# A change to a kernel

A Trainium2 kernel in raw Bass. Each change is traced through the code before it is run; then its result is given, and at the end why.

## The inputs

From the reference program:

~~~python
D_MODEL = 1024
BATCH = 1
SEQ = 1024
DEPTH = 1
MIX_WIDTH = D_MODEL
ATTN_HEAD_DIM = 64
ATTN_WIDTH = MIX_WIDTH // 2
ATTN_HEADS = ATTN_WIDTH // ATTN_HEAD_DIM
ATTN_KV_HEADS = ATTN_HEADS // 4
ATTN_KV_WIDTH = ATTN_KV_HEADS * ATTN_HEAD_DIM
WINDOW = 128
ATTN_BLOCK = 128
HGRN_KEY_DIM = 128
HGRN_WIDTH = MIX_WIDTH - ATTN_WIDTH
HGRN_HEADS = HGRN_WIDTH // HGRN_KEY_DIM
HGRN_VAL_DIM = HGRN_WIDTH // HGRN_HEADS
HGRN_KEY_WIDTH = HGRN_HEADS * HGRN_KEY_DIM
CHUNK = 64
IN_SPLITS = (ATTN_WIDTH, ATTN_KV_WIDTH, ATTN_KV_WIDTH, HGRN_KEY_WIDTH, HGRN_KEY_WIDTH, HGRN_WIDTH, HGRN_WIDTH)
IN_COLS = sum(IN_SPLITS)
IN_OFFSETS = tuple(int(s) for s in np.cumsum(IN_SPLITS)[:-1])
D_FF = ((8 * D_MODEL) // 3 + 255) // 256 * 256
CONV_WIDTH = 3
N_MOD = 6
EPS = 1e-6
POOL_WIDTH = D_MODEL // 2
POOL_WINDOWS = (2, 4, 8, 16)
N_POOL_GROUPS = len(POOL_WINDOWS)
POOL_GROUP_DIM = POOL_WIDTH // N_POOL_GROUPS
DIFF_HEAD_DIM = 64
N_DIFF_HEADS = D_MODEL // (4 * DIFF_HEAD_DIM)
def setup_inputs(seed=0):
    out = dict(first_inputs(seed))
    for name, value in second_inputs(seed + 1).items():
        if name != "x":
            out[name + "_2"] = value
    return out
def setup_inputs(seed=0):
    import zlib
    import numpy as np
    out = dict(_drawn_inputs(seed))
    spreads = {}
    factors = {'mix_norm_g': 3.098,
     'attn_sinks': 64.0,
     'attn_out_g': 9.968,
     'hgrn_lb_logits': 6.619,
     'hgrn_out_g': 5.482,
     'ffn_norm_g': 3.048,
     'conv_b': 8.0,
     'lam_q1_2': 5.934,
     'lam_k1_2': 5.034,
     'lam_q2_2': 64.0,
     'lam_k2_2': 64.0}
    for name, (base, spread) in spreads.items():
        noise = np.random.default_rng([zlib.crc32(name.encode()), seed]).standard_normal(out[name].shape)
        drawn = base * np.exp(spread * noise) if base else spread * noise
        out[name] = jnp.asarray(drawn.astype(out[name].dtype))
    for name, factor in factors.items():
        out[name] = (out[name] * factor).astype(out[name].dtype)
    return out
~~~

## The kernel

This version passes the check below. Parts that the changes do not touch are left out, as marked.

~~~python
import numpy as np
import concourse.bass as bass
from concourse import mybir
from concourse.alu_op_type import AluOpType as ALU
F32 = mybir.dt.float32
F32R = mybir.dt.float32r
U32 = mybir.dt.uint32
ACT = mybir.ActivationFunctionType
AX = mybir.AxisListType
P = 128
D = 1024
T = 1024
KD = D // P
NB = T // P
HALF = 512
FF = 2816
FT = FF // P
FG = FT // 2
EPS = 1e-6
HEADS = 4
DH = 64
WINDOWS = (2, 4, 8, 16)
LEVELS = 7
NEG = -1e30
FAR = 1e32
F_TINY = 2.0 ** -63
LAMBDA_INIT = 0.2
T_F, T_Q, T_I, T_G, T_QA, T_KA, T_VA = 0, 4, 8, 12, 16, 20, 21
IN_TILES = 22
M_SHIFT, M_SCALE, M_GATE, M_SHIFT_F, M_SCALE_F, M_GATE_F = (8 * n for n in range(6))
ADA_CHUNK = 512
ADA_FIRST = 4
ADA_REST = 8
COLS = {}
# ... lines 35 to 40 left out
NCOLS = _n
C_IDENT, C_AMASK, C_LMASK, C_DIST = 0, 128, 384, 384 + LEVELS * 64
C_CNT = C_DIST + T
C_SLOPE = C_CNT + 4 * 16
NCONST = C_SLOPE + 4
U_IN, U_OUT = 0, IN_TILES
U_FFN1 = U_OUT + KD
U_POOL = U_FFN1 + 6 * FG
U_GATE_A = U_POOL + 4
U_BR_A = U_GATE_A + KD
U_QKV = U_BR_A + 4
U_GATE_B = U_QKV + 12
U_BR_B = U_GATE_B + KD
U_OUT2 = U_BR_B + 4
U_FFN2 = U_OUT2 + KD
UNITS = U_FFN2 + 6 * FG
UPTO = {1: U_OUT, 2: U_OUT, 3: U_OUT, 4: U_FFN1, 5: U_POOL, 6: U_QKV, 7: U_GATE_B, 8: U_FFN2}
def build(nc, wstream, x_t, ada, cols_d, const_d, sinks_d, lams_d, pool_mix, x_spill, out, upto=99):
    base = 16512
    K = 1024
    def at(name, shape, dtype, offset):
        return nc.alloc_sbuf_tensor_at(name, shape, dtype, offset=base + offset)
    raw = [at(f"raw{s}", [P, 1024], F32, 4 * K * s) for s in range(2)]
    w_hi = [at(f"w_hi{s}", [P, 1024], F32R, 8 * K + 4 * K * s) for s in range(2)]
    w_lo = [at(f"w_lo{s}", [P, 1024], F32R, 16 * K + 4 * K * s) for s in range(2)]
    o = 24 * K
    def small(name, n):
        nonlocal o
        t = at(name, [P, n], F32, o)
        o += -(-4 * n // 32) * 32
        return t
# ... lines 72 to 78 left out
    mod = small("mod", 48)
# ... lines 80 to 110 left out
    h_hi = at("h_hi", [P, KD, T], F32R, A0)
    h_lo = at("h_lo", [P, KD, T], F32R, A0 + 32 * K)
# ... lines 113 to 115 left out
    xw = at("xw", [P, 26, T], F32, XW0)
    x = xw[:, 0:KD, :]
    W0 = XW0 + 32 * K
    def wk(name, shape, dtype, kib):
        return at(name, shape, dtype, W0 + int(kib * K))
# ... lines 121 to 123 left out
    sq = [wk(f"sq{s}", [P, T], F32, 64 + 4 * s) for s in range(2)]
    sq_sum = wk("sq_sum", [P, T], F32, 0)
# ... lines 126 to 129 left out
    act_hi = wk("act_hi", [P, 2, T], F32R, 44)
    act_lo = wk("act_lo", [P, 2, T], F32R, 52)
# ... lines 132 to 137 left out
    gated = wk("gated", [P, KD, T], F32, 32)
# ... lines 139 to 148 left out
    post_t = [wk(f"post_t{s}", [P, T], F32, 8 + 4 * s) for s in range(2)]
    mix_t = [wk(f"mix_t{s}", [P, T], F32, 64 + 4 * s) for s in range(2)]
    ps = [nc.alloc_psum_tensor(f"ps{s}", [P, T], F32) for s in range(4)]
    ident = const[:, C_IDENT:C_IDENT + P]
    def col(name, n=0, w=1):
        return cols[:, COLS[name][0] + n:COLS[name][0] + n + w]
    def colv(name):
        return cols[:, COLS[name][0]:COLS[name][0] + COLS[name][1]].rearrange("p (n a) -> p n a", a=1)
    def half(t, h):
        return t[:, h * HALF:(h + 1) * HALF]
    def sem(name):
        return nc.alloc_semaphore(name)
    class Chain:
        def __init__(self, eng, s):
            self.eng, self.s, self.base, self.n, self.i, self.per = eng, s, 0, 0, None, 0
        def value(self):
            return self.base + self.n if self.i is None else self.i * self.per + (self.base + self.n)
        def step(self, ins):
            ins.then_inc(self.s, 1)
            self.n += 1
        def wait(self, back=0):
            self.eng.wait_ge(self.s, self.value() - back if back else self.value())
        def enter(self, i, per):
            self.base, self.n, self.i, self.per = self.base + self.n, 0, i, per
        def leave(self, trips):
            assert self.n == self.per, (self.n, self.per)
            self.base, self.n, self.i = self.base + self.per * trips, 0, None
    raw_ready = [sem(f"raw_ready{s}") for s in range(2)]
    w_split = sem("w_split")
    unit_done = sem("unit_done")
# ... lines 179 to 182 left out
    ada_rest_ready, ada_rest_acc, ada_rest_sum, mod_rest = (sem("ada_rest_ready"), sem("ada_rest_acc"),
                                                            sem("ada_rest_sum"), sem("mod_rest"))
    sq_ready, sq_added, stat_ready, rms_ready, rinv_ready, rb_ready = (
        sem("sq_ready"), sem("sq_added"), sem("stat_ready"), sem("rms_ready"), sem("rinv_ready"), sem("rb_ready"))
    nrm_scaled, nrm_hi, h_ready = sem("nrm_scaled"), sem("nrm_hi"), sem("h_ready")
# ... lines 188 to 199 left out
    mixed_hi, mixed_ready = sem("mixed_hi"), sem("mixed_ready")
    x_back = sem("x_back")
    out_free = sem("out_free")
    ffn = [{n: sem(f"ffn{b}_{n}") for n in ("conv0", "conv", "silu", "act", "hi", "act_ready", "dn_full",
                                            "dn_free")} for b in (1, 2)]
    fin_x = sem("fin_x")
    spilled = sem("spilled")
    pl_free, pl_w, pl_pooled, pl_mixed, pl_hi, pl_ready = (
        sem(n) for n in ("pl_free", "pl_w", "pl_pooled", "pl_mixed", "pl_hi", "pl_ready"))
# ... lines 209 to 215 left out
    gb_free, bb_full, bb_free, mx_hi, mx_ready = (
        sem(n) for n in ("gb_free", "bb_full", "bb_free", "mx_hi", "mx_ready"))
    o2_free, x_back2, post_scaled, post_added = (
        sem(n) for n in ("o2_free", "x_back2", "post_scaled", "post_added"))
# ... lines 220 to 227 left out
    def _(sp):
        def load_unit(u, s, first=False):
            if not first:
                sp.wait_ge(w_split, 2 * u - 2)
            sp.dma_start(raw[s][:, :], wstream[u, :, :]).then_inc(raw_ready[s], 16)
        def load_ada(j, first=False):
            if not first:
                sp.wait_ge(ada_rest_acc, j)
            sp.dma_start(ada_rest[:, :, :], ada[ADA_FIRST + j, :, :, :]).then_inc(ada_rest_ready, 16)
        sp.dma_start(cols[:, :], cols_d).then_inc(cols_ready, 16)
        sp.dma_start(x, x_t).then_inc(x_ready, 16)
        for s in range(2):
            load_unit(s, s, first=True)
        sp.wait_ge(h_ready, KD)
        load_ada(0, first=True)
        with sp.Fori(1, ADA_REST) as i:
            for s in range(2):
                load_unit(2 * i + s, s)
            load_ada(i)
        with sp.Fori(ADA_REST, UPTO.get(upto, UNITS) // 2) as i:
            for s in range(2):
                load_unit(2 * i + s, s)
    @block.gpsimd
    def _(pool):
        pool.memset(ones[:, :], 1.0).then_inc(ones_ready, 1)
        pool.memset(eps[:, :], EPS).then_inc(eps_ready, 1)
        pool.wait_ge(ones_ready, 1)
        def split(u, s, i, first=False):
            pool.wait_ge(raw_ready[s], 16 * i + 16)
            if not first:
                pool.wait_ge(unit_done, u - 1)
            pool.tensor_tensor(w_hi[s][:, :], raw[s][:, :], ones[:, :].broadcast_to([P, 1024]),
                               ALU.mult).then_inc(w_split, 1)
            pool.wait_ge(w_split, 2 * u + 1)
            pool.tensor_tensor(w_lo[s][:, :], raw[s][:, :], w_hi[s][:, :].bitcast(F32),
                               ALU.subtract).then_inc(w_split, 1)
        for s in range(2):
            split(s, s, 0, first=True)
        with pool.Fori(1, UPTO.get(upto, UNITS) // 2) as i:
            for s in range(2):
                split(2 * i + s, s, i)
    @block.tensor
    def _(pe):
        def unit_tile(ps_out, s, nk, off, hi, lo, first_k=0, start=True, stop=True, count_last=False):
            for k in range(nk):
                wsl = slice(off + k * P, off + (k + 1) * P)
                a, z = start and k == 0, stop and k == nk - 1
                for h in range(2):
                    sl = slice(h * HALF, (h + 1) * HALF)
                    mm = pe.matmul(ps_out[:, sl], w_hi[s][:, wsl], hi[:, first_k + k, sl], start=a, stop=False)
                    if count_last and k == 0 and h == 0:
                        mm.then_inc(unit_done, 1)
                    pe.matmul(ps_out[:, sl], w_hi[s][:, wsl], lo[:, first_k + k, sl], start=False, stop=False)
                for h in range(2):
                    sl = slice(h * HALF, (h + 1) * HALF)
                    mm = pe.matmul(ps_out[:, sl], w_lo[s][:, wsl], hi[:, first_k + k, sl], start=False, stop=z)
            return mm
        def gemm_pair(i, u0, hi, lo, free):
            for s in range(2):
                pe.wait_ge(w_split, 2 * (2 * i + (u0 + s)) + 2)
                pe.wait_ge(free, 2 * i + (s + 1))
                unit_tile(ps[s], s, KD, 0, hi, lo).then_inc(unit_done, 1)
        def gemm(units, u0, hi, lo, free):
            with pe.Fori(0, units // 2) as i:
                gemm_pair(i, u0, hi, lo, free)
        def branch(u0, hi, lo, full, free):
            with pe.Fori(0, 2) as i:
                for s in range(2):
                    pe.wait_ge(w_split, 2 * (2 * i + (u0 + s)) + 2)
                    for n in range(2):
                        pe.wait_ge(free, 4 * i + (2 * s + n + 1))
                        unit_tile(ps[n], s, 4, n * 4 * P, hi, lo).then_inc(unit_done if n else full, 1)
        def norm(n, count_last=False):
            pe.wait_ge(sq_added, KD * (n + 1))
            for j in range(NB):
                mm = pe.matmul(ps[3][:, j:j + 1], sq_sum[:, j * P:(j + 1) * P], ones[:, :], start=True, stop=True)
                if count_last and j == 0:
                    mm.then_inc(unit_done, 1)
            mm.then_inc(stat_ready, 1)
            pe.wait_ge(rinv_ready, n + 1)
            for j in range(NB):
                mm = pe.matmul(ps[2][:, j * P:(j + 1) * P], rinv[:, j:j + 1].broadcast_to([P, P]), ident,
                               start=True, stop=True)
            mm.then_inc(rb_ready, 1)
        def transposes(dst, src, n=NB):
            for j in range(n):
                mm = pe.transpose(dst[:, j * P:(j + 1) * P], src[:, j * P:(j + 1) * P], ident)
            return mm
        pe.wait_ge(ones_ready, 1)
        pe.wait_ge(ada_first_acc, 1)
        for j in range(16):
            mm = pe.matmul(ps[3][:, 16 + j:17 + j], ada_acc4[:, j // 4, (j % 4) * P:(j % 4 + 1) * P], ones[:, :],
                           start=True, stop=True)
        mm.then_inc(ada_first_sum, 1)
        pe.wait_ge(const_ready, 16)
        norm(0)
        pe.wait_ge(h_ready, KD)
        pe.wait_ge(mod_first, 1)
        with pe.Fori(0, ADA_REST) as i:
            gemm_pair(i, U_IN, h_hi, h_lo, in_free)
            pe.wait_ge(ada_rest_acc, i + 1)
            for j in range(4):
                mm = pe.matmul(ps[3][:, j:j + 1], ada_acc[:, j * P:(j + 1) * P], ones[:, :], start=True, stop=True)
            mm.then_inc(ada_rest_sum, 1)
        with pe.Fori(ADA_REST, IN_TILES // 2) as i:
            gemm_pair(i, U_IN, h_hi, h_lo, in_free)
        if upto < 2:
            return
        pe.wait_ge(in_free, IN_TILES + 2)
        pe.wait_ge(mod_rest, ADA_REST)
        k_f, b_c, d_s, p_s = hb[:, 0, :], hb[:, 1, :], (hb[:, 2, :], hb[:, 3, :]), (hb[:, 4, :], hb[:, 5, :])
        k_e, k_tok, q_e, v_tok, s_t, state, v_stage = (hb[:, n, :] for n in (6, 7, 8, 9, 10, 11, 13))
# ... lines 340 to 389 left out
        def window(n, first=False):
# ... lines 391 to 423 left out
        window(0, first=True)
# ... lines 425 to 428 left out
        for g in range(HEADS):
            pe.wait_ge(at_out, g - 1) if g >= 2 else None
            for n in range(NB):
                mm = pe.transpose(ps[g % 2][:, n * P:(n + 1) * P], at_oall[:, n, g, :], ident)
            mm.then_inc(at_ot, 1)
        if upto < 4:
            return
        pe.wait_ge(mixed_ready, KD)
        gemm(KD, U_OUT, h_hi, h_lo, out_free)
        norm(1)
        if upto < 5:
            return
        def ffn_phase(f, u0, hready):
            pe.wait_ge(h_ready, hready)
            def up(t, k, unit, late=False):
                pe.wait_ge(w_split, 2 * unit + 2)
                unit_tile(ps[2 * t + k], k, KD, 0, h_hi, h_lo, count_last=late).then_inc(unit_done, 1)
            def down(i, unit):
                pe.wait_ge(f["act_ready"], 2 * i)
                pe.wait_ge(w_split, 2 * unit + 4)
                for n in range(KD):
                    if n >= 2:
                        pe.wait_ge(f["dn_free"], 8 * i + (n - 9))
                    for s in range(2):
                        mm = unit_tile(ps[2 + n % 2], s, 1, n * P, act_hi, act_lo, first_k=s,
                                       start=(s == 0), stop=(s == 1))
                        if n == KD - 1 and s == 0:
                            mm.then_inc(unit_done, 1)
                    mm.then_inc(f["dn_full"], 1)
            for t in range(2):
                for k in range(2):
                    up(t, k, u0 + 2 * t + k)
            with pe.Fori(1, FG) as i:
                pe.wait_ge(f["act"], 2 * i - 1)
                for k in range(2):
                    up(0, k, 6 * i + (u0 + k - 2))
                down(i, 6 * i + u0)
                for k in range(2):
                    pe.wait_ge(f["dn_free"], 8 * i + (k - 1))
                    up(1, k, 6 * i + (u0 + 2 + k), late=(k == 0))
            down(FG, u0 + 6 * FG - 2)
        ffn_phase(ffn[0], U_FFN1, 2 * KD)
        norm(2, count_last=True)
        norm(3)
        if upto < 6:
            return
        pe.wait_ge(h_ready, 3 * KD)
        gemm(4, U_POOL, h_hi, h_lo, pl_free)
        pe.wait_ge(pl_w, 16)
        for g in range(4):
            pe.wait_ge(pl_pooled, g + 1)
            pe.wait_ge(pl_ready, g - 1) if g >= 2 else None
            for h in range(2):
                mm = pe.matmul(half(ps[2 + g % 2], h), pool_w[:, g, :], half(pool_d, h), start=True, stop=True)
# ... lines 483 to 490 left out
        for t in range(4):
            pe.wait_ge(vd_ready, t - 1) if t >= 2 else None
            transposes(ps[t % 2], vt[:, t, :]).then_inc(vd_t, 1)
        pe.wait_ge(vd_ready, 4)
# ... lines 495 to 520 left out
        if upto < 8:
            return
        pe.wait_ge(df_out, HEADS)
        gemm(KD, U_GATE_B, h_hi, h_lo, gb_free)
        pe.wait_ge(do_ready, 4)
        branch(U_BR_B, do_hi, do_lo, bb_full, bb_free)
        pe.wait_ge(mx_ready, KD)
        gemm(KD, U_OUT2, h_hi, h_lo, o2_free)
        norm(4)
        norm(5)
        if upto < 9:
            return
        ffn_phase(ffn[1], U_FFN2, 4 * KD)
        norm(6)
    @block.scalar
    def _(act):
        chain = Chain(act, act_chain)
        def norm(n, src, ready, ntiles=KD):
            for k in range(KD):
                ready(k)
                if k >= 2:
                    act.wait_ge(sq_added, KD * n + k - 1)
                act.activation(sq[k % 2][:, :], src[:, k, :], ACT.Square).then_inc(sq_ready, 1)
            act.wait_ge(stat_ready, n + 1)
            act.activation(rms[:, :], ps[3][:, 0:NB], ACT.Sqrt, bias=eps[:, :], scale=1.0 / D).then_inc(rms_ready, 1)
        def norm_split(m, shift=None):
            for k in range(KD):
                act.wait_ge(nrm_scaled, KD * m + k + 1)
                act.activation(h_hi[:, k, :], sq[k % 2][:, :], ACT.Identity,
                               bias=(mod[:, shift + k:shift + k + 1] if shift is not None else 0.0)).then_inc(nrm_hi, 1)
        for j in range(ADA_FIRST):
            act.dma_start(ada_first[:, j, :, :], ada[j, :, :, :]).then_inc(ada_first_ready[j], 16)
# ... lines 553 to 560 left out
        act.wait_ge(eps_ready, 1)
        norm(0, x, lambda k: act.wait_ge(x_ready, 16))
        act.wait_ge(mod_first, 1)
        norm_split(0, M_SHIFT)
# ... lines 565 to 611 left out
        def window(n, first=False):
            lo = P if first else 0
            for j in range(2):
                act.wait_ge(at_m, 2 * n + (j + 1))
                for g in range(HEADS):
                    part = at_p[j][:, g * 256 + lo:(g + 1) * 256]
                    act.activation(part, part, ACT.Exp, bias=at_neg[:, 4 * j + g:4 * j + g + 1],
                                   accum_out=at_sum[:, 4 * j + g:4 * j + g + 1])
                act.activation(at_es[:, 4 * j:4 * j + 4], at_es[:, 4 * j:4 * j + 4], ACT.Exp).then_inc(at_e, 1)
                act.wait_ge(at_t, 2 * n + (j + 1))
                act.activation(p_t[j][:, 4 * lo:], ps[2][:, 4 * lo:], ACT.Copy).then_inc(at_pt, 1)
        window(0, first=True)
# ... lines 624 to 627 left out
        for g in range(HEADS):
            act.wait_ge(at_ot, g + 1)
            act.activation(xw[:, T_QA + g, :], ps[g % 2][:, :], ACT.Copy, scale=col("attn_g", g)).then_inc(at_out, 1)
        if upto < 4:
            return
# ... lines 633 to 635 left out
        for k in range(KD):
            act.activation(h_hi[:, k, :], xw[:, T_G + k, :], ACT.Copy).then_inc(mixed_hi, 1)
        norm(1, x, lambda k: act.wait_ge(out_free, 2 + k + 1))
        norm_split(1, M_SHIFT_F)
        if upto < 5:
            return
        def ffn_phase(f, conv, u0):
            def tile(i, t, tail=False):
                act.wait_ge(unit_done, u0 + 2 * t + 1 if tail else 6 * i + (u0 + 4 * t - 1))
                if conv:
                    act.wait_ge(cols_ready, 16)
                    act.activation(conv_u[:, :], ps[2 * t][:, :], ACT.Identity, scale=colv("cw2")[:, 2 * i + t, :],
                                   bias=colv("cb")[:, 2 * i + t, :]).then_inc(f["conv0"], 1)
                    act.wait_ge(f["conv"], 2 * i + (t + 1))
                    act.activation(silu_u[:, :], conv_u[:, :], ACT.Silu).then_inc(f["silu"], 1)
                else:
                    act.activation(silu_u[:, :], ps[2 * t][:, :], ACT.Silu).then_inc(f["silu"], 1)
                act.wait_ge(f["act"], 2 * i + (t + 1))
                if not tail:
                    act.wait_ge(f["dn_full"], 8 * i)
                act.activation(act_hi[:, t, :], act_f[:, :], ACT.Copy).then_inc(f["hi"], 1)
            for t in range(2):
                tile(0, t, tail=True)
            with act.Fori(1, FG) as i:
                for t in range(2):
                    tile(i, t)
        ffn_phase(ffn[0], True, U_FFN1)
        norm(2, x, lambda k: act.wait_ge(ffn[0]["dn_free"], 8 * (FG - 1) + k + 1))
        norm(3, x, lambda k: act.wait_ge(fin_x, k + 1))
        norm_split(2)
        if upto < 6:
# ... lines 667 to 670 left out
        with act.Fori(0, 2) as i:
            for s in range(2):
                act.wait_ge(unit_done, 2 * i + (U_POOL + s + 1))
                act.wait_ge(h_ready, 3 * KD)
                act.activation(pool_p[:, 2 * i + s, :], ps[s][:, :], ACT.Copy).then_inc(pl_free, 1)
        for g in range(4):
            act.wait_ge(pl_mixed, g + 1)
            act.activation(br_hi[:, g, :], ps[2 + g % 2][:, :], ACT.Copy, scale=col("pool_scale", g)).then_inc(pl_hi, 1)
        act.sem_inc(ga_free, 2)
        with act.Fori(0, KD // 2) as i:
            for s in range(2):
                act.wait_ge(unit_done, 2 * i + (U_GATE_A + s + 1))
                act.wait_ge(pl_pooled, 4)
                act.activation(gated[:, 2 * i + s, :], ps[s][:, :], ACT.Sigmoid).then_inc(ga_free, 1)
        if upto < 7:
            return
        act.wait_ge(ba_free, KD + 2)
        act.sem_inc(qkv_free, 2)
        for base_t, sc, dst in ((0, DH ** -0.5, xw[:, 0:4, :]), (4, 1.0, xw[:, 4:8, :]), (8, 1.0, vt)):
# ... lines 690 to 698 left out
        with act.Fori(0, HEADS) as h:
            act.activation(df_k[:, :], xw[:, 4 + h, :], ACT.Copy)
            act.activation(df_q[:, 0, :], xw[:, h, 0:P], ACT.Copy).then_inc(df_qs, 1)
            for i in range(NB):
# ... lines 703 to 708 left out
                if i + 1 < NB:
                    act.activation(df_q[:, (i + 1) % 2, :], xw[:, h, (i + 1) * P:(i + 2) * P], ACT.Copy).then_inc(df_qs, 1)
                act.wait_ge(df_t, NB * h + (i + 1))
                act.activation(df_at[:, 0:i + 1, :], ps[2][:, 0:nk].rearrange("p (n f) -> p n f", f=P),
                               ACT.Copy).then_inc(df_atr, 1)
                act.wait_ge(df_pv, NB * h + (i + 1))
                act.activation(df_o[:, i, :], ps[3][:, 0:P], ACT.Copy, scale=df_rec[:, 0:1]).then_inc(df_oc, 1)
            act.wait_ge(df_sq, h + 1)
            act.activation(df_rms[:, :], df_ssq[:, :], ACT.Sqrt, bias=eps[:, :], scale=1.0 / P).then_inc(df_root, 1)
            act.wait_ge(lam_exp, 2)
            act.wait_ge(df_ot, h + 1)
            act.activation(xw[:, h, :], ps[2][:, :], ACT.Copy, scale=subln8[:, :]).then_inc(df_out, 1)
        if upto < 8:
            return
        act.wait_ge(df_out, HEADS)
        for t in range(4):
            act.activation(do_hi[:, t, :], xw[:, t, :], ACT.Copy).then_inc(do_hi_ready, 1)
        act.sem_inc(gb_free, 2)
        with act.Fori(0, KD // 2) as i:
            for s in range(2):
                act.wait_ge(unit_done, 2 * i + (U_GATE_B + s + 1))
                act.wait_ge(do_ready, 4)
                act.activation(xw[:, 2 * i + s, :], ps[s][:, :], ACT.Sigmoid).then_inc(gb_free, 1)
        for n in range(KD):
            act.wait_ge(bb_free, 2 + n + 1)
            act.activation(h_hi[:, n, :], gated[:, n, :], ACT.Copy).then_inc(mx_hi, 1)
        act.wait_ge(bb_free, KD + 2)
        act.dma_start(x, x_spill).then_inc(x_back2, 16)
        act.sem_inc(o2_free, 2)
        with act.Fori(0, KD // 2) as i:
            for s in range(2):
                act.wait_ge(unit_done, 2 * i + (U_OUT2 + s + 1))
                act.wait_ge(mx_ready, KD)
                act.activation(gated[:, 2 * i + s, :], ps[s][:, :], ACT.Copy).then_inc(o2_free, 1)
        norm(4, gated, lambda k: act.wait_ge(o2_free, 2 + k + 1))
        norm(5, x, lambda k: act.wait_ge(post_added, k + 1))
        norm_split(3)
        if upto < 9:
            return
        ffn_phase(ffn[1], False, U_FFN2)
        norm(6, y_acc, lambda k: act.wait_ge(ffn[1]["dn_free"], 8 * (FG - 1) + k + 1))
        for k in range(KD):
            act.wait_ge(post_added, KD + k + 1)
            act.dma_start(out[:, k, :], x[:, k, :]).then_inc(stored, 16)
        act.wait_ge(stored, 16 * KD)
    @block.vector
    def _(dve):
        chain = Chain(dve, dve_chain)
        def norm(n):
            for k in range(KD):
                dve.wait_ge(sq_ready, KD * n + k + 1)
                if k == 0:
                    dve.tensor_copy(sq_sum[:, :], sq[0][:, :]).then_inc(sq_added, 1)
                else:
                    dve.wait_ge(sq_added, KD * n + k)
                    dve.tensor_tensor(sq_sum[:, :], sq_sum[:, :], sq[k % 2][:, :], ALU.add).then_inc(sq_added, 1)
            dve.wait_ge(rms_ready, n + 1)
            dve.reciprocal(rinv[:, :], rms[:, :]).then_inc(rinv_ready, 1)
            dve.wait_ge(rb_ready, n + 1)
        def norm_split(m, src, gain, shift=None):
            def low(k):
                dve.wait_ge(nrm_hi, KD * m + k + 1)
                if shift is None:
                    ins = dve.tensor_tensor(h_lo[:, k, :], sq[k % 2][:, :], h_hi[:, k, :].bitcast(F32), ALU.subtract)
                else:
                    ins = dve.scalar_tensor_tensor(h_lo[:, k, :], sq[k % 2][:, :], mod[:, shift + k:shift + k + 1],
                                                   h_hi[:, k, :].bitcast(F32), ALU.add, ALU.subtract)
                ins.then_inc(h_ready, 1)
            for k in range(KD):
                if k >= 2:
                    low(k - 2)
                    dve.wait_ge(h_ready, KD * m + k - 1)
                dve.scalar_tensor_tensor(sq[k % 2][:, :], src[:, k, :], gain(k), ps[2][:, :], ALU.mult,
                                         ALU.mult).then_inc(nrm_scaled, 1)
            low(KD - 2)
            low(KD - 1)
# ... lines 785 to 796 left out
        chain.step(dve.tensor_scalar(neg_lam[:, :], neg_lam[:, :], -LAMBDA_INIT, None, ALU.add))
        def ada_sum(dst, src, inc=None):
            w = ADA_CHUNK // 2
            for k in range(KD):
# ... lines 801 to 815 left out
            ada_sum(ada_acc4[:, j, :], ada_first[:, j, :, :], ada_first_acc if j == ADA_FIRST - 1 else None)
        dve.wait_ge(ada_first_sum, 1)
        chain.step(dve.tensor_tensor(mod[:, 0:16], ps[3][:, 16:32], col("ada_b", 0, 16), ALU.add))
        chain.wait()
        dve.scalar_tensor_tensor(gain_m[:, :], mod[:, M_SCALE:M_SCALE + 8], 1.0, col("mix_g", 0, 8), ALU.add,
                                 ALU.mult).then_inc(mod_first, 1)
        norm(0)
        dve.wait_ge(mod_first, 1)
        norm_split(0, x, lambda k: gain_m[:, k:k + 1], M_SHIFT)
        mod_v = mod[:, 16:48].rearrange("p (j n) -> p j n", n=4)
        ada_b_v = col("ada_b", 16, 32).rearrange("p (j n) -> p j n", n=4)
        with dve.Fori(0, ADA_REST) as j:
            chain.enter(j, 2 * KD - 1)
# ... lines 829 to 832 left out
            dve.tensor_tensor(mod_v[:, j, :], ps[3][:, 0:4], ada_b_v[:, j, :], ALU.add).then_inc(mod_rest, 1)
        dve.wait_ge(mod_rest, ADA_REST)
        dve.scalar_tensor_tensor(gain_f[:, :], mod[:, M_SCALE_F:M_SCALE_F + 8], 1.0, col("ffn_g", 0, 8), ALU.add,
                                 ALU.mult).then_inc(mod_rest, 1)
# ... lines 837 to 839 left out
        k_e, q_e, s_t, state, resets = (hb[:, n, :] for n in (6, 8, 10, 11, 12))
        dve.wait_ge(in_free, IN_TILES + 2)
        chain.step(dve.memset(resets, 1.0))
        chain.step(dve.memset(s_t, 0.0))
# ... lines 844 to 856 left out
        def copy_scores(h, lv):
            dve.wait_ge(const_ready, 16)
            dve.wait_ge(hg_s, 8 * h + (lv + 1))
            if lv:
                dve.wait_ge(hg_cp, 8 * h + lv)
            m = P >> (lv + 1)
            dst = s_t.rearrange("p (c b a m) -> p c b a m", c=NB, a=2, m=m)[:, :, :, 1, :]
            msk = lmask[:, lv, :].rearrange("p (a b m) -> p a b m", a=1, m=m).broadcast_to([P, NB, P // (2 * m), m])
            dat = ps[3][:, (lv % 2) * HALF:(lv % 2 + 1) * HALF].rearrange("p (c b m) -> p c b m", c=NB, m=m)
            dve.copy_predicated(dst, msk, dat).then_inc(hg_cp, 1)
# ... lines 867 to 874 left out
            def diffs(lv):
                m = P >> (lv + 1)
                dst = d_s[(lv + 1) % 2].rearrange("p (b a m) -> p b a m", a=2, m=m)
                b4 = b_c.rearrange("p (b a m) -> p b a m", a=2, m=m)
                mid = b4[:, :, 0, m - 1:m].broadcast_to([P, T // (2 * m), m])
                dve.tensor_tensor(dst[:, :, 0, :], mid, b4[:, :, 0, :], ALU.subtract)
                dve.tensor_tensor(dst[:, :, 1, :], b4[:, :, 1, :], mid, ALU.subtract).then_inc(hg_d, 1)
# ... lines 882 to 926 left out
        def hg_gate(h):
            dve.wait_ge(hg_ot, h + 1)
            dve.scalar_tensor_tensor(xw[:, T_G + h, :], ps[h % 2][:, :], col("hgrn_g", h), xw[:, T_G + h, :], ALU.mult,
                                     ALU.mult).then_inc(hg_done, 1)
# ... lines 931 to 948 left out
        WIN = 10
        def window(n, first=False):
# ... lines 951 to 980 left out
        window(0, first=True)
# ... lines 982 to 998 left out
        for k in range(KD):
            dve.wait_ge(mixed_hi, k + 1)
            dve.tensor_tensor(h_lo[:, k, :], xw[:, T_G + k, :], h_hi[:, k, :].bitcast(F32),
                              ALU.subtract).then_inc(mixed_ready, 1)
        dve.wait_ge(mod_rest, ADA_REST + 1)
        dve.wait_ge(x_back, 16)
        gate_m = mod[:, M_GATE:M_GATE + 8].rearrange("p (n a) -> p n a", a=1)
        gate_f = mod[:, M_GATE_F:M_GATE_F + 8]
        dve.sem_inc(out_free, 2)
        with dve.Fori(0, KD // 2) as i:
            for s in range(2):
                dve.wait_ge(unit_done, 2 * i + (U_OUT + s + 1))
                dve.scalar_tensor_tensor(xw[:, 2 * i + s, :], ps[s][:, :], gate_m[:, 2 * i + s, :], xw[:, 2 * i + s, :],
                                         ALU.mult, ALU.add).then_inc(out_free, 1)
        norm(1)
        norm_split(1, x, lambda k: gain_f[:, k:k + 1], M_SHIFT_F)
        if upto < 5:
            return
        def ffn_phase(f, conv, u0, residual):
            def product(i, t, first=False):
                u, v = ps[2 * t], ps[2 * t + 1]
                if conv:
                    dve.wait_ge(f["conv0"], 2 * i + (t + 1))
                    chain.step(dve.scalar_tensor_tensor(conv_u[:, 1:], u[:, 0:T - 1], colv("cw1")[:, 2 * i + t, :],
                                                        conv_u[:, 1:], ALU.mult, ALU.add))
                    chain.wait()
                    dve.scalar_tensor_tensor(conv_u[:, 2:], u[:, 0:T - 2], colv("cw0")[:, 2 * i + t, :],
                                             conv_u[:, 2:], ALU.mult, ALU.add).then_inc(f["conv"], 1)
                dve.wait_ge(f["silu"], 2 * i + (t + 1))
                dve.wait_ge(unit_done, u0 + 2 * t + 2 if first else 6 * i + (u0 + 4 * t))
                if not (first and t == 0):
                    dve.wait_ge(f["act_ready"], 2 * i + t)
                dve.tensor_tensor(act_f[:, :], silu_u[:, :], v[:, :], ALU.mult).then_inc(f["act"], 1)
            def low(i, t):
                dve.wait_ge(f["hi"], 2 * i + (t + 1))
                dve.tensor_tensor(act_lo[:, t, :], act_f[:, :], act_hi[:, t, :].bitcast(F32),
                                  ALU.subtract).then_inc(f["act_ready"], 1)
            def down(i):
                for n in range(KD):
                    dve.wait_ge(f["dn_full"], 8 * i + (n - 7))
                    residual(n, ps[2 + n % 2]).then_inc(f["dn_free"], 1)
            per = 2 if conv else 0
            for t in range(2):
                product(0, t, first=True)
                low(0, t)
            with dve.Fori(1, FG) as i:
                chain.enter(i - 1, per)
                product(i, 0)
                down(i)
                low(i, 0)
                product(i, 1)
                low(i, 1)
                chain.leave(FG - 1)
            down(FG)
        ffn_phase(ffn[0], True, U_FFN1,
                  lambda n, acc: dve.scalar_tensor_tensor(x[:, n, :], acc[:, :], gate_f[:, n:n + 1], x[:, n, :],
                                                          ALU.mult, ALU.add))
        norm(2)
        for k in range(KD):
            dve.scalar_tensor_tensor(x[:, k, :], x[:, k, :], col("final_g", k), ps[2][:, :], ALU.mult,
                                     ALU.mult).then_inc(fin_x, 1)
        norm(3)
        dve.wait_ge(fin_x, KD)
        norm_split(2, x, lambda k: col("pre_g", k))
        if upto < 6:
            return
        dve.wait_ge(pl_free, 2 + 4)
        for g, w in enumerate(WINDOWS):
            p = pool_p[:, g, :]
# ... lines 1068 to 1155 left out
        def mixed_low(n):
            dve.wait_ge(mx_hi, n + 1)
            dve.tensor_tensor(h_lo[:, n, :], gated[:, n, :], h_hi[:, n, :].bitcast(F32),
                              ALU.subtract).then_inc(mx_ready, 1)
        for n in range(KD):
            if n % 2:
                dve.wait_ge(unit_done, U_BR_B + n // 2 + 1)
            else:
                dve.wait_ge(bb_full, n // 2 + 1)
            chain.step(dve.tensor_tensor(mix_t[n % 2][:, :], ps[n % 2][:, :], xw[:, n, :], ALU.mult))
            chain.wait()
            dve.tensor_tensor(gated[:, n, :], gated[:, n, :], mix_t[n % 2][:, :], ALU.add).then_inc(bb_free, 1)
            if n:
                mixed_low(n - 1)
        mixed_low(KD - 1)
        def post(m, y, gain, tmp):
            for k in range(KD):
                if k >= 2:
                    dve.wait_ge(post_added, KD * m + k - 1)
                dve.scalar_tensor_tensor(tmp[k % 2][:, :], y[:, k, :], col(gain, k), ps[2][:, :], ALU.mult,
                                         ALU.mult).then_inc(post_scaled, 1)
                if k:
                    dve.wait_ge(post_scaled, KD * m + k)
                    dve.tensor_tensor(x[:, k - 1, :], x[:, k - 1, :], tmp[(k - 1) % 2][:, :],
                                      ALU.add).then_inc(post_added, 1)
            dve.wait_ge(post_scaled, KD * m + KD)
            dve.tensor_tensor(x[:, KD - 1, :], x[:, KD - 1, :], tmp[(KD - 1) % 2][:, :], ALU.add).then_inc(post_added, 1)
        norm(4)
        dve.wait_ge(x_back2, 16)
        post(0, gated, "post_g", post_t)
        norm(5)
        norm_split(3, x, lambda k: col("fpre_g", k))
        if upto < 9:
            return
        dve.memset(y_acc[:, :, :], 0.0).then_inc(y_zero, 1)
        dve.wait_ge(y_zero, 1)
        ffn_phase(ffn[1], False, U_FFN2,
                  lambda n, acc: dve.tensor_tensor(y_acc[:, n, :], y_acc[:, n, :], acc[:, :], ALU.add))
        norm(6)
        post(1, y_acc, "fpost_g", sq)
    block_cm.__exit__(None, None, None)
def constants():
    t = np.zeros((P, NCONST), np.float32)
# ... lines 1199 to 1204 left out
        second = r[(r // m) % 2 == 1]
# ... lines 1206 to 1213 left out
def columns(v):
    return np.ascontiguousarray(np.asarray(v, np.float32).reshape(-1, P).T)
def up_units(w):
    k, n = w.shape
    return w.reshape(k // P, P, n // P, P).transpose(2, 1, 0, 3).reshape(n // P, P, k)
def branch_units(w):
    u = up_units(w)
    return u.reshape(KD // 2, 2, P, HALF).transpose(0, 2, 1, 3).reshape(KD // 2, P, D)
def ffn_units(first, second, down):
    a, b, d = up_units(first), up_units(second), down.reshape(FT, P, D)
    order = [a[0], b[0], a[1], b[1]]
    for i in range(1, FG):
        order += [a[2 * i], b[2 * i], d[2 * i - 2], d[2 * i - 1], a[2 * i + 1], b[2 * i + 1]]
    return np.stack(order + [d[FT - 2], d[FT - 1]])
def kernel(**inputs):
    import concourse.bacc as bacc
# ... lines 1230 to 1264 left out
    args = {k: nc.dram_tensor(k, a.shape, mybir.dt.from_np(a.dtype), kind="ExternalInput").ap()
            for k, a in arrays.items()}
    args["x_spill"] = nc.dram_tensor("x_spill", (P, KD, T), F32, kind="Internal").ap()
    args["out"] = nc.dram_tensor("out", (P, KD, T), F32, kind="ExternalOutput").ap()
# ... lines 1269 to 1273 left out
~~~

## The check

Each version is built for the chip and then run in the instruction-level simulator with its race detector on. The run must end, and the outputs must be finite and agree with the reference within bounds. A version can fail by a data race, a semaphore race, a deadlock, NaN or inf, wrong values, a read of memory that it has not written, or a refusal by the build. The simulator fills memory that was never written with NaN and refuses most reads of bytes that still belong to an earlier tile. The race detector takes semaphore waits and drains, with what follows from them, as order. Queue order serves between TensorE's matmuls and transposes, except in the row-tile case below; on another engine it does not order a compute instruction's write after an earlier compute instruction's read, whatever the distance. It also counts as data races, when nothing orders them, two engines on one PSUM bank and 32-partition quadrant, reads included; two matmuls from different row tiles of one tiling mode into one bank and quadrant; and two Pool instructions in which different Q7 cores both read or both write the same 16 partitions, the cores being counted from each operand's start partition. A wait on an engine's compute instruction covers its earlier compute instructions. Most reads of SBUF or PSUM bytes last written under another tensor's name are refused, padding included.

## Change 1, to the kernel above

~~~diff
--- before.py
+++ after.py
@@ -268,15 +268,13 @@
                 split(2 * i + s, s, i)
     @block.tensor
     def _(pe):
-        def unit_tile(ps_out, s, nk, off, hi, lo, first_k=0, start=True, stop=True, count_last=False):
+        def unit_tile(ps_out, s, nk, off, hi, lo, first_k=0, start=True, stop=True):
             for k in range(nk):
                 wsl = slice(off + k * P, off + (k + 1) * P)
                 a, z = start and k == 0, stop and k == nk - 1
                 for h in range(2):
                     sl = slice(h * HALF, (h + 1) * HALF)
-                    mm = pe.matmul(ps_out[:, sl], w_hi[s][:, wsl], hi[:, first_k + k, sl], start=a, stop=False)
-                    if count_last and k == 0 and h == 0:
-                        mm.then_inc(unit_done, 1)
+                    pe.matmul(ps_out[:, sl], w_hi[s][:, wsl], hi[:, first_k + k, sl], start=a, stop=False)
                     pe.matmul(ps_out[:, sl], w_hi[s][:, wsl], lo[:, first_k + k, sl], start=False, stop=False)
                 for h in range(2):
                     sl = slice(h * HALF, (h + 1) * HALF)
@@ -287,8 +285,16 @@
                 pe.wait_ge(w_split, 2 * (2 * i + (u0 + s)) + 2)
                 pe.wait_ge(free, 2 * i + (s + 1))
                 unit_tile(ps[s], s, KD, 0, hi, lo).then_inc(unit_done, 1)
-        def gemm(units, u0, hi, lo, free):
-            with pe.Fori(0, units // 2) as i:
+        def first_pair(u0, hi, lo, ready, count):
+            pe.wait_ge(w_split, 2 * u0 + 4)
+            for k in range(KD):
+                pe.wait_ge(ready, count + k + 1)
+                for s in range(2):
+                    mm = unit_tile(ps[s], s, 1, k * P, hi, lo, first_k=k, start=(k == 0), stop=(k == KD - 1))
+                    if k == KD - 1:
+                        mm.then_inc(unit_done, 1)
+        def gemm(units, u0, hi, lo, free, first=0):
+            with pe.Fori(first, units // 2) as i:
                 gemm_pair(i, u0, hi, lo, free)
         def branch(u0, hi, lo, full, free):
             with pe.Fori(0, 2) as i:
@@ -297,12 +303,10 @@
                     for n in range(2):
                         pe.wait_ge(free, 4 * i + (2 * s + n + 1))
                         unit_tile(ps[n], s, 4, n * 4 * P, hi, lo).then_inc(unit_done if n else full, 1)
-        def norm(n, count_last=False):
+        def norm(n):
             pe.wait_ge(sq_added, KD * (n + 1))
             for j in range(NB):
                 mm = pe.matmul(ps[3][:, j:j + 1], sq_sum[:, j * P:(j + 1) * P], ones[:, :], start=True, stop=True)
-                if count_last and j == 0:
-                    mm.then_inc(unit_done, 1)
             mm.then_inc(stat_ready, 1)
             pe.wait_ge(rinv_ready, n + 1)
             for j in range(NB):
@@ -321,15 +325,15 @@
         mm.then_inc(ada_first_sum, 1)
         pe.wait_ge(const_ready, 16)
         norm(0)
-        pe.wait_ge(h_ready, KD)
         pe.wait_ge(mod_first, 1)
-        with pe.Fori(0, ADA_REST) as i:
+        first_pair(U_IN, h_hi, h_lo, h_ready, 0)
+        with pe.Fori(1, ADA_REST + 1) as i:
             gemm_pair(i, U_IN, h_hi, h_lo, in_free)
-            pe.wait_ge(ada_rest_acc, i + 1)
+            pe.wait_ge(ada_rest_acc, i)
             for j in range(4):
                 mm = pe.matmul(ps[3][:, j:j + 1], ada_acc[:, j * P:(j + 1) * P], ones[:, :], start=True, stop=True)
             mm.then_inc(ada_rest_sum, 1)
-        with pe.Fori(ADA_REST, IN_TILES // 2) as i:
+        with pe.Fori(ADA_REST + 1, IN_TILES // 2) as i:
             gemm_pair(i, U_IN, h_hi, h_lo, in_free)
         if upto < 2:
             return
@@ -433,31 +437,28 @@
             mm.then_inc(at_ot, 1)
         if upto < 4:
             return
-        pe.wait_ge(mixed_ready, KD)
-        gemm(KD, U_OUT, h_hi, h_lo, out_free)
+        first_pair(U_OUT, h_hi, h_lo, mixed_ready, 0)
+        gemm(KD, U_OUT, h_hi, h_lo, out_free, first=1)
         norm(1)
         if upto < 5:
             return
         def ffn_phase(f, u0, hready):
-            pe.wait_ge(h_ready, hready)
-            def up(t, k, unit, late=False):
+            def up(t, k, unit):
                 pe.wait_ge(w_split, 2 * unit + 2)
-                unit_tile(ps[2 * t + k], k, KD, 0, h_hi, h_lo, count_last=late).then_inc(unit_done, 1)
+                unit_tile(ps[2 * t + k], k, KD, 0, h_hi, h_lo).then_inc(unit_done, 1)
             def down(i, unit):
                 pe.wait_ge(f["act_ready"], 2 * i)
-                pe.wait_ge(w_split, 2 * unit + 4)
                 for n in range(KD):
+                    s = n // 4
+                    if n % 4 == 0:
+                        pe.wait_ge(w_split, 2 * unit + 2 * s + 2)
                     if n >= 2:
                         pe.wait_ge(f["dn_free"], 8 * i + (n - 9))
-                    for s in range(2):
-                        mm = unit_tile(ps[2 + n % 2], s, 1, n * P, act_hi, act_lo, first_k=s,
-                                       start=(s == 0), stop=(s == 1))
-                        if n == KD - 1 and s == 0:
-                            mm.then_inc(unit_done, 1)
-                    mm.then_inc(f["dn_full"], 1)
-            for t in range(2):
-                for k in range(2):
-                    up(t, k, u0 + 2 * t + k)
+                    unit_tile(ps[2 + n % 2], s, 2, (n % 4) * 2 * P, act_hi, act_lo).then_inc(
+                        unit_done if n % 4 == 3 else f["dn_full"], 1)
+            first_pair(u0, h_hi, h_lo, h_ready, hready)
+            for k in range(2):
+                up(1, k, u0 + 2 + k)
             with pe.Fori(1, FG) as i:
                 pe.wait_ge(f["act"], 2 * i - 1)
                 for k in range(2):
@@ -465,15 +466,15 @@
                 down(i, 6 * i + u0)
                 for k in range(2):
                     pe.wait_ge(f["dn_free"], 8 * i + (k - 1))
-                    up(1, k, 6 * i + (u0 + 2 + k), late=(k == 0))
+                    up(1, k, 6 * i + (u0 + 2 + k))
             down(FG, u0 + 6 * FG - 2)
         ffn_phase(ffn[0], U_FFN1, 2 * KD)
-        norm(2, count_last=True)
+        norm(2)
         norm(3)
         if upto < 6:
             return
-        pe.wait_ge(h_ready, 3 * KD)
-        gemm(4, U_POOL, h_hi, h_lo, pl_free)
+        first_pair(U_POOL, h_hi, h_lo, h_ready, 3 * KD)
+        gemm(4, U_POOL, h_hi, h_lo, pl_free, first=1)
         pe.wait_ge(pl_w, 16)
         for g in range(4):
             pe.wait_ge(pl_pooled, g + 1)
@@ -524,8 +525,8 @@
         gemm(KD, U_GATE_B, h_hi, h_lo, gb_free)
         pe.wait_ge(do_ready, 4)
         branch(U_BR_B, do_hi, do_lo, bb_full, bb_free)
-        pe.wait_ge(mx_ready, KD)
-        gemm(KD, U_OUT2, h_hi, h_lo, o2_free)
+        first_pair(U_OUT2, h_hi, h_lo, mx_ready, 0)
+        gemm(KD, U_OUT2, h_hi, h_lo, o2_free, first=1)
         norm(4)
         norm(5)
         if upto < 9:
@@ -535,7 +536,7 @@
     @block.scalar
     def _(act):
         chain = Chain(act, act_chain)
-        def norm(n, src, ready, ntiles=KD):
+        def norm(n, src, ready):
             for k in range(KD):
                 ready(k)
                 if k >= 2:
@@ -652,7 +653,7 @@
                     act.activation(silu_u[:, :], ps[2 * t][:, :], ACT.Silu).then_inc(f["silu"], 1)
                 act.wait_ge(f["act"], 2 * i + (t + 1))
                 if not tail:
-                    act.wait_ge(f["dn_full"], 8 * i)
+                    act.wait_ge(unit_done, 6 * i + (u0 + 2))
                 act.activation(act_hi[:, t, :], act_f[:, :], ACT.Copy).then_inc(f["hi"], 1)
             for t in range(2):
                 tile(0, t, tail=True)
@@ -735,12 +736,12 @@
         act.wait_ge(bb_free, KD + 2)
         act.dma_start(x, x_spill).then_inc(x_back2, 16)
         act.sem_inc(o2_free, 2)
-        with act.Fori(0, KD // 2) as i:
-            for s in range(2):
-                act.wait_ge(unit_done, 2 * i + (U_OUT2 + s + 1))
-                act.wait_ge(mx_ready, KD)
-                act.activation(gated[:, 2 * i + s, :], ps[s][:, :], ACT.Copy).then_inc(o2_free, 1)
-        norm(4, gated, lambda k: act.wait_ge(o2_free, 2 + k + 1))
+        act.wait_ge(mx_ready, KD)
+        def out2_tile(k):
+            act.wait_ge(unit_done, U_OUT2 + k + 1)
+            act.activation(gated[:, k, :], ps[k % 2][:, :], ACT.Copy).then_inc(o2_free, 1)
+            act.wait_ge(o2_free, 2 + k + 1)
+        norm(4, gated, out2_tile)
         norm(5, x, lambda k: act.wait_ge(post_added, k + 1))
         norm_split(3)
         if upto < 9:
@@ -754,14 +755,16 @@
     @block.vector
     def _(dve):
         chain = Chain(dve, dve_chain)
-        def norm(n):
-            for k in range(KD):
-                dve.wait_ge(sq_ready, KD * n + k + 1)
-                if k == 0:
-                    dve.tensor_copy(sq_sum[:, :], sq[0][:, :]).then_inc(sq_added, 1)
-                else:
-                    dve.wait_ge(sq_added, KD * n + k)
-                    dve.tensor_tensor(sq_sum[:, :], sq_sum[:, :], sq[k % 2][:, :], ALU.add).then_inc(sq_added, 1)
+        def add_square(n, k):
+            dve.wait_ge(sq_ready, KD * n + k + 1)
+            if k == 0:
+                dve.tensor_copy(sq_sum[:, :], sq[0][:, :]).then_inc(sq_added, 1)
+            else:
+                dve.wait_ge(sq_added, KD * n + k)
+                dve.tensor_tensor(sq_sum[:, :], sq_sum[:, :], sq[k % 2][:, :], ALU.add).then_inc(sq_added, 1)
+        def norm(n, added=KD - 1):
+            for k in range(added, KD):
+                add_square(n, k)
             dve.wait_ge(rms_ready, n + 1)
             dve.reciprocal(rinv[:, :], rms[:, :]).then_inc(rinv_ready, 1)
             dve.wait_ge(rb_ready, n + 1)
@@ -819,7 +822,7 @@
         chain.wait()
         dve.scalar_tensor_tensor(gain_m[:, :], mod[:, M_SCALE:M_SCALE + 8], 1.0, col("mix_g", 0, 8), ALU.add,
                                  ALU.mult).then_inc(mod_first, 1)
-        norm(0)
+        norm(0, added=0)
         dve.wait_ge(mod_first, 1)
         norm_split(0, x, lambda k: gain_m[:, k:k + 1], M_SHIFT)
         mod_v = mod[:, 16:48].rearrange("p (j n) -> p j n", n=4)
@@ -1002,19 +1005,20 @@
                               ALU.subtract).then_inc(mixed_ready, 1)
         dve.wait_ge(mod_rest, ADA_REST + 1)
         dve.wait_ge(x_back, 16)
-        gate_m = mod[:, M_GATE:M_GATE + 8].rearrange("p (n a) -> p n a", a=1)
+        gate_m = mod[:, M_GATE:M_GATE + 8]
         gate_f = mod[:, M_GATE_F:M_GATE_F + 8]
         dve.sem_inc(out_free, 2)
-        with dve.Fori(0, KD // 2) as i:
-            for s in range(2):
-                dve.wait_ge(unit_done, 2 * i + (U_OUT + s + 1))
-                dve.scalar_tensor_tensor(xw[:, 2 * i + s, :], ps[s][:, :], gate_m[:, 2 * i + s, :], xw[:, 2 * i + s, :],
-                                         ALU.mult, ALU.add).then_inc(out_free, 1)
+        for n in range(KD):
+            dve.wait_ge(unit_done, U_OUT + n + 1)
+            dve.scalar_tensor_tensor(x[:, n, :], ps[n % 2][:, :], gate_m[:, n:n + 1], x[:, n, :],
+                                     ALU.mult, ALU.add).then_inc(out_free, 1)
+            if n:
+                add_square(1, n - 1)
         norm(1)
         norm_split(1, x, lambda k: gain_f[:, k:k + 1], M_SHIFT_F)
         if upto < 5:
             return
-        def ffn_phase(f, conv, u0, residual):
+        def ffn_phase(f, conv, u0, last_norm, residual):
             def product(i, t, first=False):
                 u, v = ps[2 * t], ps[2 * t + 1]
                 if conv:
@@ -1033,10 +1037,15 @@
                 dve.wait_ge(f["hi"], 2 * i + (t + 1))
                 dve.tensor_tensor(act_lo[:, t, :], act_f[:, :], act_hi[:, t, :].bitcast(F32),
                                   ALU.subtract).then_inc(f["act_ready"], 1)
-            def down(i):
+            def down(i, unit, last=False):
                 for n in range(KD):
-                    dve.wait_ge(f["dn_full"], 8 * i + (n - 7))
+                    if n % 4 == 3:
+                        dve.wait_ge(unit_done, unit + (n // 4 + 1))
+                    else:
+                        dve.wait_ge(f["dn_full"], 6 * i + (n - n // 4 - 5))
                     residual(n, ps[2 + n % 2]).then_inc(f["dn_free"], 1)
+                    if last and n:
+                        add_square(last_norm, n - 1)
             per = 2 if conv else 0
             for t in range(2):
                 product(0, t, first=True)
@@ -1044,19 +1053,21 @@
             with dve.Fori(1, FG) as i:
                 chain.enter(i - 1, per)
                 product(i, 0)
-                down(i)
+                down(i, 6 * i + u0)
                 low(i, 0)
                 product(i, 1)
                 low(i, 1)
                 chain.leave(FG - 1)
-            down(FG)
-        ffn_phase(ffn[0], True, U_FFN1,
+            down(FG, u0 + 6 * FG - 2, last=True)
+        ffn_phase(ffn[0], True, U_FFN1, 2,
                   lambda n, acc: dve.scalar_tensor_tensor(x[:, n, :], acc[:, :], gate_f[:, n:n + 1], x[:, n, :],
                                                           ALU.mult, ALU.add))
         norm(2)
         for k in range(KD):
             dve.scalar_tensor_tensor(x[:, k, :], x[:, k, :], col("final_g", k), ps[2][:, :], ALU.mult,
                                      ALU.mult).then_inc(fin_x, 1)
+            if k:
+                add_square(3, k - 1)
         norm(3)
         dve.wait_ge(fin_x, KD)
         norm_split(2, x, lambda k: col("pre_g", k))
@@ -1168,7 +1179,7 @@
             if n:
                 mixed_low(n - 1)
         mixed_low(KD - 1)
-        def post(m, y, gain, tmp):
+        def post(m, y, gain, tmp, squares=None):
             for k in range(KD):
                 if k >= 2:
                     dve.wait_ge(post_added, KD * m + k - 1)
@@ -1178,18 +1189,20 @@
                     dve.wait_ge(post_scaled, KD * m + k)
                     dve.tensor_tensor(x[:, k - 1, :], x[:, k - 1, :], tmp[(k - 1) % 2][:, :],
                                       ALU.add).then_inc(post_added, 1)
+                if squares is not None and k >= 2:
+                    add_square(squares, k - 2)
             dve.wait_ge(post_scaled, KD * m + KD)
             dve.tensor_tensor(x[:, KD - 1, :], x[:, KD - 1, :], tmp[(KD - 1) % 2][:, :], ALU.add).then_inc(post_added, 1)
-        norm(4)
+        norm(4, added=0)
         dve.wait_ge(x_back2, 16)
-        post(0, gated, "post_g", post_t)
-        norm(5)
+        post(0, gated, "post_g", post_t, squares=5)
+        norm(5, added=KD - 2)
         norm_split(3, x, lambda k: col("fpre_g", k))
         if upto < 9:
             return
         dve.memset(y_acc[:, :, :], 0.0).then_inc(y_zero, 1)
         dve.wait_ge(y_zero, 1)
-        ffn_phase(ffn[1], False, U_FFN2,
+        ffn_phase(ffn[1], False, U_FFN2, 6,
                   lambda n, acc: dve.tensor_tensor(y_acc[:, n, :], y_acc[:, n, :], acc[:, :], ALU.add))
         norm(6)
         post(1, y_acc, "fpost_g", sq)
@@ -1220,7 +1233,8 @@
     u = up_units(w)
     return u.reshape(KD // 2, 2, P, HALF).transpose(0, 2, 1, 3).reshape(KD // 2, P, D)
 def ffn_units(first, second, down):
-    a, b, d = up_units(first), up_units(second), down.reshape(FT, P, D)
+    a, b = up_units(first), up_units(second)
+    d = down.reshape(FG, 2, P, 2, 4, P).transpose(0, 3, 2, 4, 1, 5).reshape(FT, P, D)
     order = [a[0], b[0], a[1], b[1]]
     for i in range(1, FG):
         order += [a[2 * i], b[2 * i], d[2 * i - 2], d[2 * i - 1], a[2 * i + 1], b[2 * i + 1]]
~~~

### Trace

1. The hunks in order.
 - `unit_tile`: loses `count_last`.
 - `first_pair` (new): fills ps[0] and ps[1] k tile by k tile, waiting on `ready` at `count + k + 1`. `gemm` gains `first`.
 - PE `norm`: loses its `unit_done` increment.
 - PE opening: `h_ready` wait replaced by `first_pair(U_IN, ..., h_ready, 0)`. The ada loop moves to 1..8.
 - U_OUT: `first_pair` on `mixed_ready`, count 0.
 - PE `ffn_phase`: entry wait removed, `down` re-laid by slot, `first_pair(u0, h_hi, h_lo, h_ready, hready)`.
 - U_POOL: `first_pair` on `h_ready`, count 3*KD. U_OUT2: on `mx_ready`, count 0.
 - ACT: unused argument dropped; `dn_full` wait becomes a `unit_done` wait; `out2_tile` merged into norm(4).
 - DVE: `add_square` split out and moved into the out, down, fin_x and post loops; new `down` waits.
 - Host: `ffn_units` reorders the down weights.

2. First pair of U_IN. `pe.wait_ge(ready, count + k + 1)` with count 0 gives h_ready 1, 2, ..., 8. DVE `low(k)` increments h_ready once per k, after `nrm_hi` k+1, so at value k+1 both h_hi[k] and h_lo[k] exist. ps[2], which DVE still reads in `norm_split`, is not touched. Both units are split at `2 * u0 + 4` = 4. At k=7, slots 0 and 1 raise unit_done to 1 and 2, as before. No earlier printed use of ps[0] or ps[1] precedes this. It closes.

3. Ada loop. Can the delay starve SP? PE iteration i runs pair i, then waits `ada_rest_acc` at i. SP iteration i loads units 2i and 2i+1 before `load_ada(i)` waits for acc i. Pair 1 needs units 2 and 3, issued before that wait. Pair 8 needs units 16 and 17, issued after load_ada(7), which needs acc 7. DVE chunk 6 depends at most on the sum of PE iteration 6, going by the printed lines; `ada_sum` itself is partly left out. Sums total 8, as `mod_rest` expects. No cycle appears.

4. U_OUT. The `out_free` wait for pair 0 is gone; who still reads ps[0] and ps[1]? ACT's `at_out` copies read `ps[g % 2]`, and ACT's `mixed_hi` increments come after them. `mixed_ready` k+1 follows `mixed_hi` k+1, and a wait on an engine's compute instruction covers its earlier compute instructions. Pair 1 waits out_free 3 and 4, which the evacuations of tiles 0 and 1 give after the increment of 2. In DVE's loop, `add_square(1, n - 1)` at n=1 waits sq_ready 9; ACT's square of tile 0 waits out_free 3, already produced. No cycle: tile 1's evacuation precedes it, and PE needs nothing else from DVE.

5. Down data. `down.reshape(FG, 2, P, 2, 4, P).transpose(0, 3, 2, 4, 1, 5)` gives (pair, column half, p, n%4, k tile, c), i.e. 4*2*128 = 1024 columns per unit. PE reads offset `(n % 4) * 2 * P + k * P` from slot n//4 against act[:, k]. The indices agree.

6. Down counts. At i=1 unit = u0+6. `dn_full` takes n = 0,1,2,4,5,6: 6 per trip, and DVE waits 1,2,3,4,5,6 from `6 * i + (n - n // 4 - 5)`. At i=2, n=0 it waits 7. For n=3 and n=7 DVE waits unit_done u0+7 and u0+8, which PE raises there. ACT waits u0+8 before overwriting act_hi, so both slots are finished. The old late increments are replaced one for one, and unit totals keep step with the pool's `unit_done, u - 1`.

7. Entry to FFN1. What value does `hready` hold? The call is a context line, unchanged: `ffn_phase(ffn[0], U_FFN1, 2 * KD)`. The removed line was `pe.wait_ge(h_ready, hready)`, a total of 16. The new line is `first_pair(u0, h_hi, h_lo, h_ready, hready)`, where count is the number before this split. So k=0 waits `16 + 0 + 1` = 17, and k=7 waits 24.

8. Could h_ready reach 17 there? Each `norm_split(m)` adds 8: low(0) to low(5) in the loop, then low(6) and low(7). DVE's own wait `h_ready, KD * m + k - 1` fixes the base of split m at 8m; at m=1, k=2 it is 9. The other old waits agree: KD, 3*KD at the pool, 4*KD at FFN2. After norm_split(1) the value is therefore 16. The next increment is in `norm_split(2, ...)`, which DVE issues after `ffn_phase(ffn[0], ...)`, norm(2) and norm(3).

9. Following the wait. PE stops at h_ready >= 17 with unit_done at U_FFN1 = 30. ACT's `tile(0, 0, tail=True)` waits unit_done 31. DVE's `product(0, 0, first=True)` waits `conv0` 1 from that ACT tile. Pool waits unit_done for unit 32, since it needs 31, and SP stalls behind w_split. Nothing else increments h_ready. PE waits for DVE, DVE for ACT, ACT for PE.

10. Remaining places. U_POOL passes 3*KD and so waits 25 to 32, while only 24 can be there: the same fault. FFN2 passes 4*KD and waits 33 to 40, above the final total of 32. `out2_tile` waits mx_ready 8, then unit_done per tile; U_OUT2 uses count 0, which is right. `post` with squares=5 adds k-2 after post_added k-1, and norm(5) takes the last two; this order can be met.

11. Weighing. The layout, unit counts and bank handovers before FFN1 close. The base passed at FFN1 is one split too high, so the cyclic wait is met on every schedule, ahead of the same mistake at U_POOL and FFN2. The forecast is a hang at the first matmul of FFN1.

Verdict before the run: it deadlocks (chance of passing: 3 in 100).

### Result

The version deadlocked.

~~~text
DeadlockException: Deadlock detected!
simulate(): machine quiescent with 43 timeline(s) still parked — deadlock:
  core 0 I-1326: parked on SemWait { wait: SyncWait { sync_type: semaphore, id: 129, ant_name: Some("h_ready"), wait_mode: sem_ge_imm, wait_value: Some(17), wait_reg: None }, receive_overhead_ns: 29 }
  core 0 I-1344: parked on DeviceA
~~~

## Trying a fix

Steps 7 and 10 found it: `h_ready` stops at 16, the message waits for 17, so counts must drop by KD. Separately, `first_pair(U_OUT2, ...)` waits only `mx_ready` 1, and `branch` reached only `bb_free` 8, so tiles 6 and 7 may be overwritten unread: `bb_free` must reach 10.

~~~diff
--- before.py
+++ after.py
@@ -469,10 +469,10 @@
                     up(1, k, 6 * i + (u0 + 2 + k))
             down(FG, u0 + 6 * FG - 2)
-        ffn_phase(ffn[0], U_FFN1, 2 * KD)
+        ffn_phase(ffn[0], U_FFN1, KD)
         norm(2)
         norm(3)
         if upto < 6:
             return
-        first_pair(U_POOL, h_hi, h_lo, h_ready, 3 * KD)
+        first_pair(U_POOL, h_hi, h_lo, h_ready, 2 * KD)
         gemm(4, U_POOL, h_hi, h_lo, pl_free, first=1)
         pe.wait_ge(pl_w, 16)
@@ -526,4 +526,5 @@
         pe.wait_ge(do_ready, 4)
         branch(U_BR_B, do_hi, do_lo, bb_full, bb_free)
+        pe.wait_ge(bb_free, KD + 2)
         first_pair(U_OUT2, h_hi, h_lo, mx_ready, 0)
         gemm(KD, U_OUT2, h_hi, h_lo, o2_free, first=1)
@@ -532,5 +533,5 @@
         if upto < 9:
             return
-        ffn_phase(ffn[1], U_FFN2, 4 * KD)
+        ffn_phase(ffn[1], U_FFN2, 3 * KD)
         norm(6)
     @block.scalar
~~~

The three first pairs now wait 9 to 16, 17 to 24 and 25 to 32, which splits 1, 2 and 3 supply. The `bb_free` wait of 10 is met by DVE without further PE work, and puts the evacuation of both branch banks before U_OUT2 writes them. The remaining risk is a left-out alias reached by the earlier `sq_sum` writes, or another bank handover that the hang hid; the printed counts show none. Chance of passing: 86 in 100.

The patched version passed the check.

The pass confirms the lowered `h_ready` bases and shows no fault left in the simulator; the patched version was not run on a chip. The patch cures the hang. No run tested the `bb_free` hunk alone, so the race it closes is read from the code. That hunk gives up overlap: by `bb_free` 10, DVE has already brought `mx_ready` to 6, so only the last two k tiles can still overlap the split. No further place needs mending.

## Why change 1 failed

A per-tile wait on `count + k + 1` needs in `count` the total before the current split. The passing kernel handed `hready` to a wait for the full total, so the same argument was right there. The rule comes from the code's own counts. A chip would hang too: the wait is unsatisfiable, which the Trainium skill's "Debugging Trainium Hangs" page names as a cause.

For the banks, a matmul that starts a new group over an old one's columns must come after the last read of the old one. Before the change, the wait on `mx_ready` at `KD` and the wait on `o2_free` gave that order at U_OUT2.

The trace in hindsight. Steps 7 to 9 decided it, and they hold. The `h_ready` waits that step 10 names at U_POOL and FFN2 are the same fault; the patched version lowers both, and its pass takes the run through them. At U_OUT2, step 10 checked the count and did not ask which reads of ps[0] and ps[1] the removed waits had protected. Step 3 rested partly on the left-out `ada_sum`; the park at FFN1's wait shows that the run got past it.

To carry over. When one wait for a total becomes a wait per tile on a base, recompute the base at every call. Also list which accesses the removed full wait was ordering, bank reads among them.
